# Memory-query projection of each SSM group moved to the two-bank hi/lo GEMM, with its evacuation split between the Scalar and Vector engines

A Trainium2 kernel in raw Bass, reviewed for correctness before it was run.

## The reference

~~~python
import math
import jax, jax.numpy as jnp
from jax import lax
import numpy as np
D_MODEL = 1024
BATCH = 1
SEQ = 256
DEPTH = 1
ATTN_HEADS = 8
ATTN_HEAD_DIM = D_MODEL // ATTN_HEADS
ATTN_WIDTH = ATTN_HEADS * ATTN_HEAD_DIM
MOBA_BLOCK = 256
MOBA_TOPK = 3
MOBA_Q_CHUNK = 32
REL_BUCKETS = 32
REL_MAX_DIST = 1024
SSM_INNER = 2 * D_MODEL
SSM_HEAD_DIM = 64
SSM_HEADS = SSM_INNER // SSM_HEAD_DIM
SSM_GROUPS = 4
SSM_HEADS_PER_GROUP = SSM_HEADS // SSM_GROUPS
SSM_STATE = 128
SSM_CONV = 4
SSM_CHUNK = 256
SSM_CONV_DIM = SSM_INNER + 2 * SSM_GROUPS * SSM_STATE
MEM_LEN = 256
MEM_HEADS = 4
MEM_HEAD_DIM = D_MODEL // MEM_HEADS
MEM_WIDTH = MEM_HEADS * MEM_HEAD_DIM
N_BRANCHES = 3
FFN_HIDDEN = ((8 * D_MODEL // 3 + 255) // 256) * 256
FFN_CONV = 3
NORM_EPS = 1e-6
IN_SIZES = (ATTN_WIDTH, ATTN_WIDTH, ATTN_WIDTH, SSM_INNER, SSM_CONV_DIM, SSM_HEADS, MEM_WIDTH, N_BRANCHES * D_MODEL)
IN_WIDTH = ATTN_WIDTH * 3 + SSM_INNER + SSM_CONV_DIM + SSM_HEADS + MEM_WIDTH + N_BRANCHES * D_MODEL
kernel_name = 'hybrid_moba_ssd_memory_gated_block'
def rms_norm(x, g):
    xf = x.astype(jnp.float32)
    y = xf * lax.rsqrt(jnp.mean(xf * xf, axis=-1, keepdims=True) + NORM_EPS)
    return (y * g.astype(jnp.float32)).astype(x.dtype)
def gated_group_rms_norm(y, z, g):
    v = y.astype(jnp.float32) * jax.nn.silu(z.astype(jnp.float32))
    shp = v.shape
    v = v.reshape(shp[:-1] + (SSM_GROUPS, shp[-1] // SSM_GROUPS))
    v = v * lax.rsqrt(jnp.mean(v * v, axis=-1, keepdims=True) + NORM_EPS)
    return (v.reshape(shp) * g.astype(jnp.float32)).astype(z.dtype)
def causal_dwconv(x, w, b):
    k_w, c = w.shape
    y = lax.conv_general_dilated(x, w[:, None, :].astype(x.dtype), window_strides=(1,),
                                 padding=[(k_w - 1, 0)], dimension_numbers=('NWC', 'WIO', 'NWC'),
                                 feature_group_count=c)
    return y + b.astype(x.dtype)
def t5_bucket(dist):
    n = jnp.maximum(dist, 0)
    max_exact = REL_BUCKETS // 2
    nf = jnp.maximum(n, max_exact).astype(jnp.float32)
    large = max_exact + (jnp.log(nf / max_exact) / math.log(REL_MAX_DIST / max_exact)
                         * (REL_BUCKETS - max_exact)).astype(jnp.int32)
    large = jnp.minimum(large, REL_BUCKETS - 1)
    return jnp.where(n < max_exact, n, large)
def moba_attention(q, k, v, rel_bias):
    bsz, s_len, n_h, d_h = q.shape
    nb = -(-s_len // MOBA_BLOCK)
    s_pad = nb * MOBA_BLOCK
    pad = s_pad - s_len
    q, k, v = [jnp.pad(t, ((0, 0), (0, pad), (0, 0), (0, 0))).transpose(0, 2, 1, 3) for t in (q, k, v)]
    kb = k.reshape(bsz, n_h, nb, MOBA_BLOCK, d_h)
    vb = v.reshape(bsz, n_h, nb, MOBA_BLOCK, d_h)
    k_mean = jnp.mean(kb.astype(jnp.float32), axis=3)
    q_blk = jnp.arange(s_pad) // MOBA_BLOCK
    gate = jnp.einsum('bhsd,bhnd->bhsn', q.astype(jnp.float32), k_mean)
    fully_past = jnp.arange(nb)[None, :] < q_blk[:, None]
    gate = jnp.where(fully_past, gate, -jnp.inf)
    topk = min(MOBA_TOPK, nb)
    _, sel = lax.top_k(gate, topk)
    scale = d_h ** -0.5
    bias_tab = rel_bias.T
    b_idx = jnp.arange(bsz)[:, None, None]
    h_idx = jnp.arange(n_h)[None, :, None]
    j = jnp.arange(MOBA_BLOCK)
    def one_chunk(ci):
        start = ci * MOBA_Q_CHUNK
        q_c = lax.dynamic_slice_in_dim(q, start, MOBA_Q_CHUNK, axis=2).astype(jnp.float32) * scale
        sel_c = lax.dynamic_slice_in_dim(sel, start, MOBA_Q_CHUNK, axis=2)
        qpos = start + jnp.arange(MOBA_Q_CHUNK)
        own = start // MOBA_BLOCK
        valid = jnp.arange(topk) < own
        sel_flat = sel_c.reshape(bsz, n_h, MOBA_Q_CHUNK * topk)
        k_sel = kb[b_idx, h_idx, sel_flat].reshape(bsz, n_h, MOBA_Q_CHUNK, topk, MOBA_BLOCK, d_h)
        v_sel = vb[b_idx, h_idx, sel_flat].reshape(bsz, n_h, MOBA_Q_CHUNK, topk, MOBA_BLOCK, d_h)
        k_own = lax.dynamic_index_in_dim(kb, own, axis=2, keepdims=False)
        v_own = lax.dynamic_index_in_dim(vb, own, axis=2, keepdims=False)
        dist_sel = qpos[:, None, None] - (sel_c[..., None] * MOBA_BLOCK + j)
        bias_sel = bias_tab[h_idx[..., None, None], t5_bucket(dist_sel)]
        s_sel = jnp.einsum('bhqd,bhqkjd->bhqkj', q_c, k_sel.astype(jnp.float32)) + bias_sel
        s_sel = jnp.where(valid[:, None], s_sel, -jnp.inf)
        dist_own = qpos[:, None] - (own * MOBA_BLOCK + j)[None, :]
        s_own = jnp.einsum('bhqd,bhjd->bhqj', q_c, k_own.astype(jnp.float32)) + bias_tab[:, t5_bucket(dist_own)]
        s_own = jnp.where(dist_own >= 0, s_own, -jnp.inf)
        s_all = jnp.concatenate([s_sel.reshape(bsz, n_h, MOBA_Q_CHUNK, topk * MOBA_BLOCK), s_own], axis=-1)
        p = jax.nn.softmax(s_all, axis=-1)
        p_sel = p[..., :topk * MOBA_BLOCK].reshape(bsz, n_h, MOBA_Q_CHUNK, topk, MOBA_BLOCK)
        p_own = p[..., topk * MOBA_BLOCK:]
        o = (jnp.einsum('bhqkj,bhqkjd->bhqd', p_sel, v_sel.astype(jnp.float32))
             + jnp.einsum('bhqj,bhjd->bhqd', p_own, v_own.astype(jnp.float32)))
        return o.astype(v.dtype)
    out = lax.map(one_chunk, jnp.arange(s_pad // MOBA_Q_CHUNK))
    out = out.transpose(1, 0, 3, 2, 4).reshape(bsz, s_pad, n_h * d_h)
    return out[:, :s_len]
def ssd_chunked_scan(xh, dt, a_neg, bm, cm, d_skip):
    bsz, s_len = xh.shape[:2]
    L = SSM_CHUNK
    nc = -(-s_len // L)
    pad = nc * L - s_len
    xf = xh.astype(jnp.float32)
    def chunks(t, tail):
        t = jnp.pad(t, [(0, 0), (0, pad)] + [(0, 0)] * (t.ndim - 2))
        return jnp.moveaxis(t.reshape((bsz, nc, L) + tail), 1, 0)
    x_c = chunks(xf * dt[..., None], (SSM_GROUPS, SSM_HEADS_PER_GROUP, SSM_HEAD_DIM))
    a_c = chunks(dt * a_neg, (SSM_GROUPS, SSM_HEADS_PER_GROUP))
    b_c = chunks(bm.astype(jnp.float32), (SSM_GROUPS, SSM_STATE))
    c_c = chunks(cm.astype(jnp.float32), (SSM_GROUPS, SSM_STATE))
    causal = jnp.tril(jnp.ones((L, L), dtype=bool))
    def step(state, inp):
        xc, ac, bc, cc = inp
        acs = jnp.cumsum(ac, axis=1)
        seg = acs[:, :, None] - acs[:, None, :]
        decay = jnp.exp(jnp.where(causal[None, :, :, None, None], seg, -jnp.inf))
        cb = jnp.einsum('blgn,bsgn->blsg', cc, bc)
        y_diag = jnp.einsum('blsg,blsgh,bsghp->blghp', cb, decay, xc)
        y_off = jnp.einsum('blgn,bghpn->blghp', cc, state) * jnp.exp(acs)[..., None]
        decay_end = jnp.exp(acs[:, -1:] - acs)
        new_state = (state * jnp.exp(acs[:, -1])[..., None, None]
                     + jnp.einsum('bsgn,bsgh,bsghp->bghpn', bc, decay_end, xc))
        return new_state, y_diag + y_off
    state0 = jnp.zeros((bsz, SSM_GROUPS, SSM_HEADS_PER_GROUP, SSM_HEAD_DIM, SSM_STATE), jnp.float32)
    _, ys = lax.scan(step, state0, (x_c, a_c, b_c, c_c))
    y = jnp.moveaxis(ys, 0, 1).reshape(bsz, nc * L, SSM_HEADS, SSM_HEAD_DIM)[:, :s_len]
    return y + d_skip.astype(jnp.float32)[:, None] * xf
def memory_cross_attention(qm, mem, mem_norm_g, w_mem_kv):
    bsz, s_len = qm.shape[:2]
    kv = rms_norm(mem, mem_norm_g) @ w_mem_kv
    km, vm = jnp.split(kv, 2, axis=-1)
    km = km.reshape(bsz, -1, MEM_HEADS, MEM_HEAD_DIM).astype(jnp.float32)
    vm = vm.reshape(bsz, -1, MEM_HEADS, MEM_HEAD_DIM).astype(jnp.float32)
    s = jnp.einsum('bshd,bmhd->bhsm', qm.astype(jnp.float32) * MEM_HEAD_DIM ** -0.5, km)
    p = jax.nn.softmax(s, axis=-1)
    o = jnp.einsum('bhsm,bmhd->bshd', p, vm)
    return o.reshape(bsz, s_len, MEM_WIDTH).astype(qm.dtype)
def hybrid_layer(h, mem, rel_bias, mix_norm_g, w_in, b_gate, ssm_conv_w, ssm_conv_b, ssm_dt_bias,
                 ssm_A_log, ssm_D, ssm_norm_g, mem_norm_g, w_mem_kv, w_br_attn, w_br_ssm, w_br_mem,
                 w_out, ffn_norm_g, w_ffn_up, ffn_conv_w, ffn_conv_b, w_ffn_down):
    bsz, s_len, _ = h.shape
    u = rms_norm(h, mix_norm_g)
    proj = u @ w_in
    split_points = []
    acc = 0
    for sz in IN_SIZES[:-1]:
        acc += sz
        split_points.append(acc)
    q, k, v, z, xbc, dt_raw, qm, gate_logits = jnp.split(proj, split_points, axis=-1)
    hs = (bsz, s_len, ATTN_HEADS, ATTN_HEAD_DIM)
    o_attn = moba_attention(q.reshape(hs), k.reshape(hs), v.reshape(hs), rel_bias)
    xbc = jax.nn.silu(causal_dwconv(xbc, ssm_conv_w, ssm_conv_b))
    xs, bm, cm = jnp.split(xbc, [SSM_INNER, SSM_INNER + SSM_GROUPS * SSM_STATE], axis=-1)
    dt = jax.nn.softplus(dt_raw.astype(jnp.float32) + ssm_dt_bias.astype(jnp.float32))
    a_neg = -jnp.exp(ssm_A_log.astype(jnp.float32))
    y = ssd_chunked_scan(xs.reshape(bsz, s_len, SSM_HEADS, SSM_HEAD_DIM), dt, a_neg,
                         bm.reshape(bsz, s_len, SSM_GROUPS, SSM_STATE),
                         cm.reshape(bsz, s_len, SSM_GROUPS, SSM_STATE), ssm_D)
    o_ssm = gated_group_rms_norm(y.reshape(bsz, s_len, SSM_INNER), z, ssm_norm_g)
    o_mem = memory_cross_attention(qm.reshape(bsz, s_len, MEM_HEADS, MEM_HEAD_DIM), mem, mem_norm_g, w_mem_kv)
    gates = jax.nn.sigmoid((gate_logits + b_gate).reshape(bsz, s_len, N_BRANCHES, D_MODEL))
    merged = (gates[:, :, 0] * (o_attn @ w_br_attn) + gates[:, :, 1] * (o_ssm @ w_br_ssm)
              + gates[:, :, 2] * (o_mem @ w_br_mem))
    h = h + merged @ w_out
    hid = causal_dwconv(rms_norm(h, ffn_norm_g) @ w_ffn_up, ffn_conv_w, ffn_conv_b)
    g_ff, up = jnp.split(hid, 2, axis=-1)
    return h + (jax.nn.silu(g_ff) * up) @ w_ffn_down
def setup_inputs(seed: int = 0) -> dict:
    key = jax.random.key(seed)
    ks = jax.random.split(key, 24)
    f32 = jnp.float32
    def nrm(k, shape, scale):
        return jax.random.normal(k, shape, f32) * scale
    L = DEPTH
    D = D_MODEL
    F2 = 2 * FFN_HIDDEN
    dt0 = jnp.exp(jax.random.uniform(ks[8], (L, SSM_HEADS), f32, math.log(1e-3), math.log(1e-1)))
    return {
        'x': nrm(ks[0], (BATCH, SEQ, D), 1.0),
        'mem': nrm(ks[1], (BATCH, MEM_LEN, D), 1.0),
        'rel_bias': nrm(ks[2], (REL_BUCKETS, ATTN_HEADS), 0.3),
        'mix_norm_g': 1.0 + nrm(ks[3], (L, D), 0.05),
        'w_in': nrm(ks[4], (L, D, IN_WIDTH), D ** -0.5),
        'b_gate': nrm(ks[5], (L, N_BRANCHES * D), 0.1),
        'ssm_conv_w': nrm(ks[6], (L, SSM_CONV, SSM_CONV_DIM), SSM_CONV ** -0.5),
        'ssm_conv_b': nrm(ks[7], (L, SSM_CONV_DIM), 0.02),
        'ssm_dt_bias': dt0 + jnp.log(-jnp.expm1(-dt0)),
        'ssm_A_log': jnp.log(jax.random.uniform(ks[9], (L, SSM_HEADS), f32, 1.0, 16.0)),
        'ssm_D': 1.0 + nrm(ks[10], (L, SSM_HEADS), 0.1),
        'ssm_norm_g': 1.0 + nrm(ks[11], (L, SSM_INNER), 0.05),
        'mem_norm_g': 1.0 + nrm(ks[12], (L, D), 0.05),
        'w_mem_kv': nrm(ks[13], (L, D, 2 * MEM_WIDTH), D ** -0.5),
        'w_br_attn': nrm(ks[14], (L, ATTN_WIDTH, D), ATTN_WIDTH ** -0.5),
        'w_br_ssm': nrm(ks[15], (L, SSM_INNER, D), SSM_INNER ** -0.5),
        'w_br_mem': nrm(ks[16], (L, MEM_WIDTH, D), MEM_WIDTH ** -0.5),
        'w_out': nrm(ks[17], (L, D, D), D ** -0.5),
        'ffn_norm_g': 1.0 + nrm(ks[18], (L, D), 0.05),
        'w_ffn_up': nrm(ks[19], (L, D, F2), D ** -0.5),
        'ffn_conv_w': nrm(ks[20], (L, FFN_CONV, F2), FFN_CONV ** -0.5),
        'ffn_conv_b': nrm(ks[21], (L, F2), 0.02),
        'w_ffn_down': nrm(ks[22], (L, FFN_HIDDEN, D), FFN_HIDDEN ** -0.5),
        'final_norm_g': 1.0 + nrm(ks[23], (D,), 0.05),
    }
def reference(x, mem, rel_bias, mix_norm_g, w_in, b_gate, ssm_conv_w, ssm_conv_b, ssm_dt_bias, ssm_A_log,
              ssm_D, ssm_norm_g, mem_norm_g, w_mem_kv, w_br_attn, w_br_ssm, w_br_mem, w_out, ffn_norm_g,
              w_ffn_up, ffn_conv_w, ffn_conv_b, w_ffn_down, final_norm_g):
    h = x
    for l in range(DEPTH):
        h = hybrid_layer(h, mem, rel_bias, mix_norm_g[l], w_in[l], b_gate[l], ssm_conv_w[l], ssm_conv_b[l],
                         ssm_dt_bias[l], ssm_A_log[l], ssm_D[l], ssm_norm_g[l], mem_norm_g[l], w_mem_kv[l],
                         w_br_attn[l], w_br_ssm[l], w_br_mem[l], w_out[l], ffn_norm_g[l], w_ffn_up[l],
                         ffn_conv_w[l], ffn_conv_b[l], w_ffn_down[l])
    return rms_norm(h, final_norm_g)
_drawn_inputs = setup_inputs
def setup_inputs(seed=0):
    import zlib
    import numpy as np
    out = dict(_drawn_inputs(seed))
    spreads = {}
    factors = {'b_gate': 2.681,
     'ssm_conv_b': 12.764,
     'mem_norm_g': 8.0,
     'ffn_conv_b': 11.756,
     'rel_bias': 7.014,
     'ssm_D': 4.634,
     'ssm_norm_g': 7.461,
     'ffn_norm_g': 4.865}
    for name, (base, spread) in spreads.items():
        noise = np.random.default_rng([zlib.crc32(name.encode()), seed]).standard_normal(out[name].shape)
        drawn = base * np.exp(spread * noise) if base else spread * noise
        out[name] = __import__('jax').numpy.asarray(drawn.astype(out[name].dtype))
    for name, factor in factors.items():
        out[name] = (out[name] * factor).astype(out[name].dtype)
    return out
~~~

## The kernel before

This version passed the check below.

Parts that the change does not touch are left out, as marked.

~~~python
import numpy as np
import concourse.bass as bass
from concourse import mybir
F32 = mybir.dt.float32
F32R = mybir.dt.float32r
ALU = mybir.AluOpType
ACT = mybir.ActivationFunctionType
AX = mybir.AxisListType.X
P = 128
KB = 1024
EPS = 1e-6
MASKED = -1e30
D = 1024
T = 256
NT = T // P
KT = D // P
HEADS, DH = 8, 128
BUCKETS, MAX_DIST = 32, 1024
SSM = 2 * D
SHD = 64
SHEADS = SSM // SHD
GROUPS, STATE = 4, 128
HPG = SHEADS // GROUPS
GC = SSM // GROUPS
GT = GC // P
TAPS = 4
CONV_T = (SSM + 2 * GROUPS * STATE) // P
MHEADS, MDH = 4, 256
FFN = 2816
FTAPS = 3
FT = FFN // P
F_STEPS = FFN // 256
QC, KC, VC = 0, D, 2 * D
ZC = 3 * D
XC = ZC + SSM
BC = XC + SSM
CC = BC + GROUPS * STATE
DTC = CC + GROUPS * STATE
QMC = DTC + SHEADS
GATEC = QMC + D
SLOTS = 3
Q = 32
CW = 256
CHUNK = KT * CW
RW = 2 * CW
HK = KT // 2
K_BANKS = (0, 1)
V_BANKS, G1_BANKS, OUT_BANKS, H_BANKS = (2, 5), (0, 7), ((2, 3), (6, 7)), (4, 5, 0, 3)
SUM_BANKS, GATE_BANKS = (0, 1), (6, 7)
Y_PARTS = ((0, 0, 512, 4), (0, 512, 512, 5), (1, 0, 512, 6), (1, 512, 256, 1), (1, 768, 256, 3))
Y_STAT = (6, 7, 8, 9, 0)
X_HALVES = ((4, 0), (5, 0), (6, 0), (7, 0), (1, 0), (2, 0), (3, 0), (4, T))
SSM_BANKS = SUM_BANKS, (2, 3)
LAG = 2 * P - 1
BIAS_W = 3 * P
RA, RB, RC, RD, RE, RF, RG = 0, 8, 12, 16, 20, 24, 26
RL = RG + F_STEPS - 2
MERGE = [(half, kind, kh) for half in range(2) for kind, n in (("ssm", 4), ("gate0", 2), ("attn", 2), ("gate2", 2),
                                                               ("mem", 2)) for kh in range(n)]
MIDDLE = len(MERGE) // 2 + 1
LAST = {"ssm": 3, "gate0": 1, "attn": 1, "gate2": 1, "mem": 1}
DT_STEPS = 15
ATANH = (0.6666666663487307, 0.4000001361856799, 0.2857015771328347, 0.22267825103576466, 0.1743618998736301, 0.20882213339364528)
def constants():
    p, c = np.arange(P)[:, None], np.arange(P)[None, :]
    upper = (c >= p).astype(np.float32)
    ones = np.ones((P, P), np.float32)
    square = np.concatenate([np.eye(P, dtype=np.float32), upper, ones, upper, ones], axis=1)
    dist = LAG - np.arange(BIAS_W)
    n = np.maximum(dist, 0)
    half = BUCKETS // 2
    far = np.maximum(n, half).astype(np.float32)
# ... lines 73 to 79 left out
def build(nc, x, mem, w_in, b_gate, w_mem_kv, w_br_attn, w_br_ssm, w_br_mem, w_out, w_ffn_up, w_ffn_down,
# ... lines 81 to 107 left out
    R = 100
# ... lines 109 to 192 left out
    ps = nc.alloc_psum_tensor("ps", [P, 8, 512], F32)
    acs_d = nc.dram_tensor("acs_d", (SHEADS, T), F32, kind="Internal").ap()
    group_d = nc.dram_tensor("group_d", (GROUPS, T), F32, kind="Internal").ap()
    factor_d = nc.dram_tensor("factor_d", (GROUPS, T), F32, kind="Internal").ap()
    m_factor_d = nc.dram_tensor("m_factor_d", (T,), F32, kind="Internal").ap()
    bias_once = nc.dram_tensor("bias_once", (HEADS, BIAS_W), F32, kind="Internal").ap()
    bias_d = nc.dram_tensor("bias_d", (HEADS, P, BIAS_W), F32, kind="Internal").ap()
# ... lines 200 to 246 left out
    def load(sp, r, s, w, col):
        sp.wait_ge(lo_ready[s], r + 1)
        src = w[:, bass.ds(col, CW)].rearrange("(k p) n -> p k n", p=P)
        dst = w_raw[:, s, :].rearrange("p (k n) -> p k n", k=KT)
        for half in (slice(KT // 2, KT), slice(0, KT // 2)):
            sp.dma_start(dst[:, half, :], src[:, half, :]).then_inc(loaded[s], 16)
    def load_bc(sp, r, g):
        sp.wait_ge(lo_ready[0], r + 1)
        dst = w_raw[:, 0, :].rearrange("p (k n) -> p k n", k=KT)
        for j, col in enumerate((BC, CC)):
            src = w_in[0][:, bass.ds(col + STATE * g, STATE)].rearrange("(k p) n -> p k n", p=P)
            sp.dma_start(dst[:, :, j * P:(j + 1) * P], src).then_inc(loaded[0], 16)
    def load_wide(sp, r, s, w, n):
        sp.wait_ge(lo_ready[s], r + 1)
        half, kh = n
        src = w[kh * HK * P:(kh + 1) * HK * P, half:half + RW].rearrange("(k p) n -> p k n", p=P)
# ... lines 263 to 265 left out
    def load_down(sp, r, s, f):
        sp.wait_ge(lo_ready[s], r + 1)
        src = w_ffn_down[0][bass.ds(2 * P * f, 2 * P), :].rearrange("(k p) n -> p k n", p=P)
        dst = w_raw[:, s, :].rearrange("p (k n) -> p k n", k=2)
        for k in range(2):
            sp.dma_start(dst[:, k, :], src[:, k, :]).then_inc(loaded[s], 16)
    def split_hi(act, r, s, first=False):
        act.wait_ge(loaded[s], 32 * (r + 1) if s > 1 else 32 * r)
        if not first:
            act.wait_ge(gemm_done[s], r)
        act.activation(w_hi[:, s, :], w_raw[:, s, :], ACT.Copy).then_inc(hi_ready[s], 1)
    def split_lo(dve, r, s):
        dve.wait_ge(hi_ready[s], r + 1)
        dve.tensor_tensor(w_lo[:, s, :], w_raw[:, s, :], w_hi[:, s, :].bitcast(F32),
                          ALU.subtract).then_inc(lo_ready[s], 1)
    def gemm_cols(pe, r, s, hi, lo, k0=0, banks=None, free=None, start=True, stop=True, tiles=None, between=None):
        pe.wait_ge(lo_ready[s], r + 2)
        for b in [s] if free is None else free:
            pe.wait_ge(bank_free[b], r + 1)
# ... lines 285 to 289 left out
        mm.then_inc(gemm_done[s], 1)
    def cols_part(pe, s, j, ks, o, hi, lo, k0=0, start=True, stop=True, tiles=None, **kw):
        for k in ks:
            if tiles is not None:
# ... lines 294 to 297 left out
        return mm
    def gemm_both(pe, s, banks, both, other=None):
        for j in range(2):
            if other is not None and j:
# ... lines 302 to 317 left out
    def gemm_wide(pe, r, kh, hi, lo):
        pe.wait_ge(lo_ready[2], r + 2)
        if kh == 0:
            pe.wait_ge(bank_free[2], r + 1)
# ... lines 322 to 336 left out
                       bank < 4 and k == 0, False, skip_group_check=True)
        return mm
    def open_bank(pe, b):
        z = zero_s[:].bitcast(mybir.dt.bfloat16)
        pe.matmul(ps[:, b, :].rearrange("p (a n) -> p a n", n=P), z, z.unsqueeze(1).to_broadcast([P, 4, P]),
                  start=True, stop=False, skip_group_check=True)
    def keep_warm(pe, n):
        z = zero_s[:].bitcast(mybir.dt.bfloat16)
        for _ in range(n):
            pe.matmul(ps[:, 3, :].rearrange("p (a n) -> p a n", n=P), z, z.unsqueeze(1).to_broadcast([P, 4, P]),
                      start=True, stop=True)
    def turn(pe, src, k, t, bank):
        o = (k % 2) * T + t * P
        return pe.transpose(ps[:, bank, o:o + P], src[:, t, k * P:(k + 1) * P], ident)
    def x_half(k):
        bank, at = X_HALVES[k]
        return ps[:, bank, at:at + T]
    def part_of(w, j):
        return w[:, 0, :].rearrange("p (k n) -> p k n", k=KT)[:, :, j * P:(j + 1) * P]
    def halfcols(n):
        return slice(n % 2 * (D // 2), (n % 2 + 1) * (D // 2))
    def q_banks(i):
        return (6, 7) if i else (3, 4)
    def part_pair(banks, n):
        return ps[:, banks[0]:banks[1] + 1, n * T:(n + 1) * T]
    def attend_bank(n):
        return (0, 0, 2, 6)[n - 1]
    def halves(b):
        return ps[:, b, :].rearrange("p (a n) -> p a n", a=2)
    def on_all(v, n):
        return v.rearrange("(a d) -> a d", a=1).to_broadcast([P, n])
    def rows(v):
        return v.rearrange("(c p) -> c p", p=P)
    def conv_tile(s, j, g):
        return GROUPS * GT + GROUPS * j + g if s == 0 else GT * g + 2 * (s - 1) + j
    with nc.Block() as block:
        @block.sync
        def _(sp):
            wi = w_in[0]
            x_tiles = x[0].rearrange("(t p) d -> p t d", p=P)
            sp.dma_start(x_nat[:, 0, 0:D], x_tiles[:, 0, :]).then_inc(x_in[0], 16)
            sp.dma_start(x_nat[:, 1, 0:D], x_tiles[:, 1, :]).then_inc(x_in[1], 16)
            sp.dma_start(cols_mix[:], mix_cols).then_inc(gain_in, 16)
            sp.dma_start(sq[:, 0:P], square[:, 0:P]).then_inc(const_in, 16)
            sp.dma_start(bias_s[0:BUCKETS + 1, :], bias_cols).then_inc(relb_in, 16)
            first_b, first_c = (wi[:, col:col + STATE].rearrange("(k p) n -> p k n", p=P) for col in (BC, CC))
            slot = w_raw[:, 0, :].rearrange("p (k n) -> p k n", k=KT)
            for n, ks in enumerate((slice(0, KT // 2), slice(KT // 2, KT))):
                sp.dma_start(slot[:, ks, 0:P], first_b[:, ks, :]).then_inc(first_in[n], 16)
# ... lines 386 to 488 left out
        def _(pe):
# ... lines 490 to 500 left out
            def turn_x(t, ks):
                for k in ks:
                    pe.wait_ge(x_scaled, 1 + t + (k >= HK) * t)
                    mm = pe.transpose(x_half(k)[:, t * P:(t + 1) * P], x_nat[:, t, k * P:(k + 1) * P], ident)
                    if t:
                        mm.then_inc(x_turned, 1)
            def first_part(n, j, ks, tiles=None):
                pe.wait_ge(first_lo, n)
                return cols_part(pe, 0, j, ks, ps[:, 0, j * T:(j + 1) * T], tok_hi, tok_lo, start=False, stop=False,
# ... lines 510 to 536 left out
            gemm_cols(pe, 0, 2, tok_hi, tok_lo)
            def decay_sums():
                pe.wait_ge(masks_in, 16)
                pe.wait_ge(dt_step, DT_STEPS)
                pe.matmul(ps[:, 7, 0:SHEADS], tri_wide[:, 0:P], da_s[:, 0, :], start=True, stop=True)
                pe.matmul(ps[:, 7, SHEADS:2 * SHEADS], tri_wide[:, P:2 * P], da_s[:, 0, :], start=True, stop=False)
                pe.matmul(ps[:, 7, SHEADS:2 * SHEADS], tri_wide[:, 0:P], da_s[:, 1, :], start=False, stop=True)
                row = ps[0:2 * SHEADS, 7, T:T + P]
                pe.matmul(row[0:SHEADS], da_s[:, 0, :], tri_wide[:, 0:P], start=True, stop=True)
                pe.matmul(row[SHEADS:2 * SHEADS], da_s[:, 0, :], tri_wide[:, P:2 * P], start=True, stop=False)
                pe.matmul(row[SHEADS:2 * SHEADS], da_s[:, 1, :], tri_wide[:, 0:P], start=False,
                          stop=True).then_inc(acs_mm, 1)
            def rest_of_group(g, between=None):
                r = 2 * g + 1
                gemm_cols(pe, r, 0, tok_hi, tok_lo, between=between)
                gemm_cols(pe, r, 1, tok_hi, tok_lo)
                pe.wait_ge(conv_done, 3 * g + 3)
                for t in range(NT):
                    for c in range(GT):
                        mm = pe.transpose(ps[:, 3 + t, c * P:(c + 1) * P], conv_o[:, 2 + c, t * P:(t + 1) * P], ident)
                mm.then_inc(xg_turned, 1)
                pe.matmul(ps[:, 5, 0:T], conv_o[:, 0, 0:P], conv_o[:, 1, :], start=True, stop=True)
                pe.matmul(ps[:, 5, T:T + P], conv_o[:, 0, P:T], conv_o[:, 1, P:T], start=True,
                          stop=True).then_inc(cb_mm, 1)
                gemm_cols(pe, r, 2, tok_hi, tok_lo)
            def scan(n):
                pe.wait_ge(xdt_ready, 2 * n)
                pe.wait_ge(decay_cb, n)
                for h in range(HPG):
                    half, c = SHD * (h % 2), h // 2
                    o = ps[half:half + SHD, 6 + c // 2, (c % 2) * T:(c % 2 + 1) * T]
                    pe.matmul(o, x_dt[:, 0, h * SHD:(h + 1) * SHD], decay[:, h, 0:T], start=True, stop=False)
                    mm = pe.matmul(o[:, P:T], x_dt[:, 1, h * SHD:(h + 1) * SHD], decay[:, h, T:T + P], start=False,
                                   stop=True)
                mm.then_inc(y_mm, 1)
            rest_of_group(0, decay_sums)
            with pe.Fori(1, GROUPS) as g:
                gemm_cols(pe, 2 * g, 0, tok_hi, tok_lo)
                gemm_cols(pe, 2 * g, 1, tok_hi, tok_lo)
                gemm_cols(pe, 2 * g, 2, tok_hi, tok_lo)
                scan(g)
                rest_of_group(g)
            def scores(i):
                pe.wait_ge(bank_free[0], RB + 2 + i)
                pe.wait_ge(bank_free[1], RB + 2 + i)
                pe.wait_ge(pt_ready, 2 * i)
                for a in range(2):
                    pe.matmul(ps[:, 3 + a, 0:P], q_t[:, a, 0:P], k_t[:, a, 0:P], start=True, stop=True)
                    mm = pe.matmul(ps[:, 3 + a, P:3 * P], q_t[:, a, P:T], k_t[:, a, :], start=True, stop=True)
# ... lines 586 to 603 left out
            def keys(i):
                pe.wait_ge(lo_ready[0], RB + i + 2)
                pe.wait_ge(bank_free[0], RB + i + 1)
                if i == 0:
                    pe.wait_ge(bank_free[1], RB + 1)
                if i == 1:
                    pe.wait_ge(y_step, GT * GROUPS)
                if i > 2:
                    pe.wait_ge(oa_lo_s, i - 2)
                gemm_both(pe, 0, K_BANKS, tok)
            def queries(i):
                pe.wait_ge(lo_ready[1], RB + i + 2)
                pe.wait_ge(bank_free[1], RB + i + 1)
                if i == 0:
# ... lines 618 to 642 left out
            def gate1_part(i):
                pe.wait_ge(lo_ready[0], RC + i + 2)
                if i % 2 == 0:
                    pe.wait_ge(bank_free[0], RC + i + 1)
# ... lines 647 to 788 left out
            def down(r, s, n, hi, lo, first=False):
                pe.wait_ge(hid_lo_s, n)
                pe.wait_ge(lo_ready[s], r + 2)
                down_part(pe, s, 0, hi, lo, first)
                down_part(pe, s, 1, hi, lo, first).then_inc(gemm_done[s], 1)
# ... lines 794 to 808 left out
            pe.wait_ge(hid_lo_s, F_STEPS)
            pe.wait_ge(lo_ready[0], RL + 3)
            for n in range(len(Y_PARTS)):
                down_end(pe, n).then_inc(down_done, 1)
        @block.scalar
        def _(act):
# ... lines 815 to 822 left out
            def first_split(j, n, done):
                act.wait_ge((second_in if j else first_in)[n], 16)
                act.activation(part_of(w_hi, j)[:, halves_k[n]], part_of(w_raw, j)[:, halves_k[n]],
                               ACT.Copy).then_inc(done, 1)
            def tokens_hi(ks):
                for k in ks:
                    act.wait_ge(x_turned, k + 1)
                    act.activation(tok_hi[:, k, :], x_half(k), ACT.Copy, scale=cols_mix[:, k:k + 1]).then_inc(x_hi, 1)
            first_split(0, 0, first_hi)
            first_split(0, 1, first_hi)
# ... lines 833 to 837 left out
            act.wait_ge(dtw_in, 16)
            act.activation(wdt_both[:, :, 0:SHEADS], wdt_raw[:], ACT.Copy).then_inc(wdt_hi_s, 1)
            for n, done in ((0, first_hi), (1, hi_ready[1])):
                ks = slice(n * CHUNK // 2, (n + 1) * CHUNK // 2)
                act.wait_ge(third_in[n], 16)
                act.activation(w_hi[:, 1, ks], w_raw[:, 1, ks], ACT.Copy).then_inc(done, 1)
            split_hi(act, 0, 2, first=True)
            act.wait_ge(params_in, 16)
            act.activation(a_neg[:], dt_rows[:, 1, :], ACT.Exp).then_inc(a_exp, 1)
            act.wait_ge(dt_mm, 1)
            act.activation(dt_raw[0:2 * SHEADS, :], ps[0:2 * SHEADS, 4, 0:T], ACT.Copy).then_inc(dt_copied, 1)
            def load_acs(g):
                act.dma_start(acs_b[:, bass.ds(HPG * g, HPG), :], acs_d[bass.ds(HPG * g, HPG), :].rearrange(
                    "(a h) t -> a h t", a=1).to_broadcast([P, HPG, T])).then_inc(acs_in, 16)
            def group(g, first=False, last=False):
                r = 2 * g
                for s in range(SLOTS):
# ... lines 855 to 857 left out
                    for j in range(2):
                        c = conv_tile(s, j, g)
                        act.activation(conv_a[:, s, j, :], ps[:, s, j * T:(j + 1) * T], ACT.Identity,
                                       bias=cols_conv[:, TAPS, bass.ds(c, 1)],
                                       scale=cols_conv[:, TAPS - 1, bass.ds(c, 1)])
                    act.activation(pad_x[:, s, :, TAPS - 1:], halves(s), ACT.Copy).then_inc(bank_free[s], 1)
                    if first and s == 0:
                        act.wait_ge(dt_step, 2)
                        act.activation(dt_w[2][:], dt_w[1][:], ACT.Exp).then_inc(dt_exp, 1)
                    split_hi(act, r + 1, s)
                    if first and s == 2:
                        act.wait_ge(acs_mm, 1)
                        act.activation(acs_s[:].rearrange("p t h -> p (t h)"), ps[:, 7, 0:NT * SHEADS],
                                       ACT.Copy).then_inc(acs_ready, 1)
                        act.activation(acs_row[0:2 * SHEADS, :], ps[0:2 * SHEADS, 7, T:T + P],
                                       ACT.Copy).then_inc(acs_ready, 1)
                        act.wait_ge(acs_ready, 2)
                        for t in range(NT):
# ... lines 876 to 878 left out
                    act.activation(tanh_a[:, s], conv_a[:, s], ACT.Tanh).then_inc(conv_tanh, 1)
                if not first:
                    exponents(g, 0, range(0, HPG // 2))
                    if not last:
                        load_acs(g + 1)
                for s in range(2):
                    act.wait_ge(gemm_done[s], r + 2)
                    act.wait_ge(conv_done, 3 * g + s + 1)
                    act.activation(tanh_a[:, s], halves(s), ACT.Tanh, scale=0.5).then_inc(z_tanh, 1)
                    split_hi(act, r + 2, s)
                    if first:
                        if s == 0:
                            act.wait_ge(acs_out, 16 * NT)
                            load_acs(0)
                        for t in range(NT) if s else ():
                            exponents(g, t, range(HPG))
                            if t == 0:
                                load_acs(1)
                    elif s == 0:
                        exponents(g, 0, range(HPG // 2, HPG))
                    else:
                        squares(g)
                        exponents(g, 1, range(HPG))
                act.wait_ge(gemm_done[2], r + 2)
                act.activation(qm[:, bass.ds(2 * g, 2), :], halves(2), ACT.Copy).then_inc(bank_free[2], 1)
                split_hi(act, r + 2, 2)
                act.wait_ge(seg_ready, 2 * g + 2)
                act.activation(decay[:], decay[:], ACT.Exp, scale=-1.0).then_inc(decay_ready, 1)
            def exponents(g, t, heads):
                act.wait_ge(acs_in, 16 * g + 16)
                if heads[0] == 0 and t == 0:
                    act.wait_ge(y_mm, g)
                c, first = ((slice(0, T), 0), (slice(T, T + P), P))[t]
                for h in heads:
                    at = bass.ds(HPG * g + h, 1)
                    a = act.activation(decay[:, h, c], acs_b[:, at, first:T].squeeze(1), ACT.Relu,
                                       bias=acs_s[:, t, at], scale=-1.0)
                if heads[-1] == HPG - 1:
                    a.then_inc(seg_ready, 1)
            def squares(n):
                act.wait_ge(v_ready, n)
                act.wait_ge(sq_step, 2 * n - 2)
                act.activation(sq_v[:], v_ssm[:, bass.ds(GT * n - GT, GT), :], ACT.Square).then_inc(squared, 1)
            group(0, first=True)
            with act.Fori(1, GROUPS - 1) as g:
                group(g)
            group(GROUPS - 1, last=True)
            def attended_hi(n):
                act.wait_ge(o_mm, n)
                act.activation(oa_hi[:, 2 * n - 2:2 * n, :], halves(attend_bank(n)), ACT.Copy).then_inc(oa_hi_s, 1)
            def heads(i, first=False):
                r = RB + i
                act.wait_ge(gemm_done[0], r + 1)
                act.activation(k_t[:], part_pair(K_BANKS, 1), ACT.Copy).then_inc(low_part, 1)
                split_hi(act, r + 1, 0)
                act.wait_ge(gemm_done[1], r + 1)
                act.activation(q_t[:], part_pair(q_banks(i), 1), ACT.Copy, scale=DH ** -0.5).then_inc(low_part, 1)
                if i > 1:
                    attended_hi(i - 1)
                if not first:
                    act.wait_ge(p_turned, 2 * i - 1)
                    act.activation(prob_t[:, 0, :], ps[:, 3, 0:3 * P], ACT.Copy).then_inc(pt_ready, 1)
                split_hi(act, r + 1, 1)
                if first:
# ... lines 943 to 946 left out
                if i % 2:
                    act.wait_ge(gemm_done[2], r + 1)
                    for t in range(NT):
                        act.activation(v_t[:, t, :], ps[:, V_BANKS[t], :], ACT.Copy).then_inc(bank_free[2], 1)
                split_hi(act, r + 1, 2)
                act.wait_ge(s_neg, i + 1)
# ... lines 953 to 961 left out
            def mem_high(j):
                act.wait_ge(m_scaled, j + 1)
                act.activation(me_hi[:, 2 * j:2 * j + 2, :], mem_x[:, 2 * j:2 * j + 2, :], ACT.Copy).then_inc(m_hi, 1)
            squares(GROUPS)
            act.wait_ge(m_factor_moved, 16)
# ... lines 967 to 983 left out
            def mem_attended_hi(n):
                act.wait_ge(mo_mm, n)
                act.activation(om_hi[:, 2 * n - 2:2 * n, :], halves(6), ACT.Copy).then_inc(om_hi_s, 1)
            def mem_head(i, first=False):
                r = RC + i
                act.wait_ge(bank_free[2], RB + 1)
                if not first:
                    act.wait_ge(ms_mm, i)
                act.activation(qm_hi[:], qm[:, 2 * i:2 * i + 2, :], ACT.Copy).then_inc(qm_hi_s, 1)
                if first:
                    attended_hi(3)
                    act.wait_ge(p_turned, 7)
                    act.activation(prob_t[:, 0, :], ps[:, 3, 0:3 * P], ACT.Copy).then_inc(pt_ready, 1)
                    act.wait_ge(p_turned, 8)
                    act.wait_ge(group_kept, 48)
                    act.dma_start(rstd_g[:], factor_d.unsqueeze(0).to_broadcast([P, GROUPS, T])).then_inc(rstd_g_in, 16)
                else:
# ... lines 1001 to 1004 left out
                    act.wait_ge(mp_turned, i)
                    act.activation(mprob_hi[:], halves(4), ACT.Copy).then_inc(mpt_hi_s, 1)
                split_hi(act, r + 1, 0)
                act.wait_ge(gemm_done[1], r + 1)
                act.activation(km_hi[:], halves(1), ACT.Copy).then_inc(km_hi_s, 1)
                split_hi(act, r + 1, 1)
                if i % 2:
                    act.wait_ge(bank_free[0], r + 2)
                    at = g1[:, :, RW * (i // 2):RW * (i // 2 + 1)]
                    act.activation(at, at, ACT.Tanh, scale=0.5).then_inc(gate_tanh_s, 1)
                act.wait_ge(norm_step, GT * i + GT)
                act.activation(os_hi[:, bass.ds(GT * i, GT), :], o_tmp[:], ACT.Copy).then_inc(os_hi_s, 1)
                if i % 2:
                    act.wait_ge(gemm_done[2], r + 1)
                    for t in range(NT):
                        act.activation(vm_hi[:, t, :], ps[:, V_BANKS[t], :], ACT.Copy).then_inc(vm_hi_s, 1)
                act.wait_ge(ms_neg, i + 1)
                for t in range(NT):
# ... lines 1023 to 1114 left out
        def _(dve):
            dve.memset(zero_s[:], 0.0).then_inc(zeros_set, 1)
            for s in range(SLOTS):
                dve.memset(pad_x[:, s, 0, 0:TAPS - 1], 0.0).then_inc(lo_ready[s], 1)
                dve.memset(pad_x[:, s, 1, 0:TAPS - 1], 0.0).then_inc(bank_free[s], 1)
            dve.memset(pow_c[:], -0.5).then_inc(small_set, 1)
# ... lines 1121 to 1133 left out
            def tokens_lo(ks):
                for k in ks:
                    dve.wait_ge(x_hi, k + 1)
                    dve.scalar_tensor_tensor(tok_lo[:, k, :], x_half(k), cols_mix[:, k:k + 1],
                                             tok_hi[:, k, :].bitcast(F32), ALU.mult, ALU.subtract).then_inc(x_lo, 1)
            dve.wait_ge(first_hi, 1)
            first_split_lo(0, 0, first_lo)
# ... lines 1141 to 1148 left out
            dve.wait_ge(first_lo, 4)
            dve.memset(pad_x[:, 0, 1, 0:TAPS - 1], 0.0).then_inc(lo_ready[0], 1)
            dve.wait_ge(wdt_hi_s, 1)
            dve.tensor_tensor(wdt_both[:, :, SHEADS:2 * SHEADS], wdt_raw[:], wdt_both[:, :, 0:SHEADS].bitcast(F32),
                              ALU.subtract).then_inc(wdt_lo_s, 1)
            dve.tensor_tensor(fold[0:2 * SHEADS, :], ident[0:2 * SHEADS, 0:SHEADS],
                              ident[0:2 * SHEADS, SHEADS:2 * SHEADS], ALU.add).then_inc(fold_set, 1)
            for n, ready, done in ((0, (first_hi, 4), first_lo), (1, (hi_ready[1], 1), lo_ready[1])):
                ks = slice(n * CHUNK // 2, (n + 1) * CHUNK // 2)
# ... lines 1158 to 1160 left out
            dve.wait_ge(params_in, 16)
            dve.tensor_scalar(cols_conv, cols_conv, 0.5, None, ALU.mult).then_inc(params_ready, 1)
            dve.tensor_scalar(cols_up[:, :, 0:FT], cols_up[:, :, 0:FT], 0.5, None, ALU.mult).then_inc(params_ready, 1)
            v, m, e, s_, q, p = dt_w
            steps = [0]
# ... lines 1166 to 1189 left out
            def scan_out(n):
                dve.wait_ge(y_mm, n)
                for c in range(GT):
                    dve.scalar_tensor_tensor(y_sum[:, c, :], conv_o[:, 2 + c, :],
                                             cols_skip[:, bass.ds(GT * n - GT + c, 1)],
                                             ps[:, 6 + c // 2, (c % 2) * T:(c % 2 + 1) * T], ALU.mult,
                                             ALU.add).then_inc(y_step, 1)
                dve.wait_ge(y_step, GT * n)
                dve.scalar_tensor_tensor(v_ssm[:, bass.ds(GT * n - GT, GT), :], z_act[:], 0.5, y_sum[:], ALU.mult,
                                         ALU.mult).then_inc(v_ready, 1)
            def group(g, first=False):
                r = 2 * g
                def convolve(s):
                    dve.wait_ge(bank_free[s], r + 2)
                    for tap in range(TAPS - 1):
                        for j in range(2):
# ... lines 1206 to 1208 left out
                            dve.scalar_tensor_tensor(
                                conv_a[:, s, j, :], pad_x[:, s, j, tap:tap + T],
                                cols_conv[:, tap, bass.ds(conv_tile(s, j, g), 1)], conv_a[:, s, j, :], ALU.mult,
                                ALU.add).then_inc(conv_step, 1)
                def activate(s):
                    dve.wait_ge(conv_tanh, 3 * g + s + 1)
# ... lines 1215 to 1223 left out
                if first:
                    softplus_rest()
                activate(0)
                convolve(1)
                split_lo(dve, r + 1, 1)
                if first:
                    activate(1)
                convolve(2)
                split_lo(dve, r + 1, 2)
                if not first:
                    scan_out(g)
                    dve.wait_ge(v_ready, g)
                    activate(1)
                activate(2)
                silu_z(0)
                silu_z(1)
                dve.wait_ge(xg_turned, g + 1)
                for t in range(NT):
                    dve.tensor_tensor(x_dt[:, t, :].rearrange("p (h n) -> p h n", n=SHD),
                                      ps[:, 3 + t, :].rearrange("p (h n) -> p h n", n=SHD),
                                      dt_s[:, t, bass.ds(HPG * g, HPG)].unsqueeze(2).to_broadcast([P, HPG, SHD]),
                                      ALU.mult).then_inc(xdt_ready, 1)
                dve.wait_ge(cb_mm, g + 1)
                dve.tensor_tensor(cb[:], ps[:, 5, 0:3 * P], cb_mask, ALU.mult).then_inc(cb_masked, 1)
                split_lo(dve, r + 2, 2)
                dve.wait_ge(cb_masked, g + 1)
                dve.wait_ge(decay_ready, g + 1)
                dve.tensor_tensor(decay[:], decay[:], cb[:].unsqueeze(1).to_broadcast([P, HPG, 3 * P]),
                                  ALU.mult).then_inc(decay_cb, 1)
                if not first:
                    sum_squares(g)
            def sum_squares(n):
                dve.wait_ge(squared, n)
                dve.tensor_tensor(sq_h[:], sq_v[:, 0:2, :], sq_v[:, 2:4, :], ALU.add).then_inc(sq_step, 1)
                dve.wait_ge(sq_step, 2 * n - 1)
                dve.tensor_tensor(sq_g[:, bass.ds(n - 1, 1), :], sq_h[:, 0:1, :], sq_h[:, 1:2, :],
                                  ALU.add).then_inc(sq_step, 1)
            split_lo(dve, 0, 2)
            softplus_first()
            group(0, first=True)
            with dve.Fori(1, GROUPS) as g:
                group(g)
            def mem_scale(j):
                for k in (2 * j, 2 * j + 1):
                    ins = dve.scalar_tensor_tensor(mem_x[:, k, :], mem_x[:, k, :],
                                                   cols_gate[:, 3 * KT + k:3 * KT + k + 1], m_factor[:], ALU.mult,
                                                   ALU.mult)
                ins.then_inc(m_scaled, 1)
            def mem_low(j):
                dve.wait_ge(m_hi, j + 1)
                two = slice(2 * j, 2 * j + 2)
                dve.tensor_tensor(me_lo[:, two, :], mem_x[:, two, :], me_hi[:, two, :].bitcast(F32),
                                  ALU.subtract).then_inc(m_lo, 2)
            def attended_lo(n):
                dve.wait_ge(oa_hi_s, n)
                two = slice(2 * n - 2, 2 * n)
                dve.tensor_tensor(oa_lo[:, two, :], halves(attend_bank(n)), oa_hi[:, two, :].bitcast(F32),
                                  ALU.subtract).then_inc(oa_lo_s, 1)
            def heads(i, first=False):
                r = RB + i
                dve.wait_ge(low_part, 2 * i + 1)
                dve.tensor_tensor(k_t[:], part_pair(K_BANKS, 0), k_t[:], ALU.add).then_inc(bank_free[0], 1)
                split_lo(dve, r + 1, 0)
                dve.wait_ge(low_part, 2 * i + 2)
                dve.scalar_tensor_tensor(q_t[:], part_pair(q_banks(i), 0), DH ** -0.5, q_t[:], ALU.mult,
                                         ALU.add).then_inc(bank_free[1], 1)
                if i > 1:
                    attended_lo(i - 1)
                if not first:
                    dve.wait_ge(p_turned, 2 * i)
                    dve.tensor_copy(prob_t[:, 1, :], ps[:, 4, 0:3 * P]).then_inc(pt_ready, 1)
                split_lo(dve, r + 1, 1)
                if first:
                    scan_out(GROUPS)
                    dve.wait_ge(bias_in, 32)
                    dve.wait_ge(v_ready, GROUPS)
                if i == 1:
                    dve.wait_ge(group_mm, 1)
                    dve.tensor_scalar(group_s[:], ps[:, 7, 0:T], 1.0 / GC, EPS, ALU.mult, ALU.add).then_inc(group_var, 1)
                dve.wait_ge(s_mm, i + 1)
                dve.tensor_tensor(prob[:], ps[:, 3:5, 0:3 * P], bias_t[:, bass.ds(2 * i, 2), :],
                                  ALU.add).then_inc(s_biased, 1)
                dve.wait_ge(s_biased, i + 1)
                dve.tensor_reduce(soft[:, 0, 0:2], prob[:, :, 0:P], AX, ALU.max).then_inc(s_max, 1)
                dve.tensor_reduce(soft[:, 0, 2:4], prob[:, :, P:3 * P], AX, ALU.max).then_inc(s_max, 1)
                dve.wait_ge(s_max, 2 * i + 2)
                dve.tensor_scalar(soft[:, 1, :], soft[:, 0, :], -1.0, None, ALU.mult).then_inc(s_neg, 1)
                if i == 1:
                    dve.wait_ge(m_factor_moved, 32)
# ... lines 1313 to 1332 left out
            def low(bank, hi, lo, ready, n, done):
                dve.wait_ge(ready, n)
                dve.tensor_tensor(lo[:], halves(bank), hi[:].bitcast(F32), ALU.subtract).then_inc(done, 1)
            def mem_attended_lo(n):
                dve.wait_ge(om_hi_s, n)
# ... lines 1338 to 1340 left out
            def mem_head(i, first=False):
                r = RC + i
                dve.wait_ge(qm_hi_s, i + 1)
                dve.tensor_tensor(qm_lo[:], qm[:, 2 * i:2 * i + 2, :], qm_hi[:].bitcast(F32), ALU.subtract).then_inc(
                    qm_low, 1)
                if i == 1:
# ... lines 1347 to 1351 left out
                if i % 2:
                    dve.wait_ge(gemm_done[0], r + 1)
                    dve.wait_ge(*((bias_in, 48), (bias_g1_in, 16))[i // 2])
                    for t in range(NT):
                        dve.tensor_tensor(g1[:, t, RW * (i // 2):RW * (i // 2 + 1)], ps[:, G1_BANKS[t], :],
                                          bias_g1[i // 2][:], ALU.add).then_inc(bank_free[0], 1)
                split_lo(dve, r + 1, 0)
                if first:
# ... lines 1360 to 1380 left out
                dve.wait_ge(ms_mm, i + 1)
                dve.tensor_reduce(msoft[:, 0, :], halves(3), AX, ALU.max).then_inc(ms_max, 1)
                dve.wait_ge(ms_max, i + 1)
                dve.tensor_scalar(msoft[:, 1, :], msoft[:, 0, :], -(MDH ** -0.5), None, ALU.mult).then_inc(ms_neg, 1)
                dve.wait_ge(mp_exp, 2 * i + 2)
                dve.reciprocal(msoft[:, 3, :], msoft[:, 2, :]).then_inc(mp_rec, 1)
# ... lines 1387 to 1396 left out
            def merge_out(n):
# ... lines 1398 to 1403 left out
                if kind == "ssm":
                    dve.wait_ge(gate_tanh_s, 2)
                    for t in range(NT):
                        dve.scalar_tensor_tensor(merged[:, t, cols], g1[:, t, cols], 1.0, ps[:, SSM_BANKS[half][t], :],
                                                 ALU.add, ALU.mult).then_inc(sums_out, 1)
                elif kind in ("gate0", "gate2"):
                    j = int(kind == "gate2")
                    dve.wait_ge(bias_in, 80)
                    dve.wait_ge(sums_out, 6 * half + 4 * j)
                    for t in range(NT):
                        dve.tensor_tensor(gate_t[:, t, :], ps[:, GATE_BANKS[t], :], bias_g02[j][:, cols],
                                          ALU.add).then_inc(gates_out, 1)
                else:
                    j = int(kind == "mem")
# ... lines 1418 to 1593 left out
_INS = ("x", "mem", "rel_bias", "w_in", "b_gate", "w_mem_kv", "w_br_attn", "w_br_ssm", "w_br_mem", "w_out",
# ... lines 1595 to 1597 left out
def kernel(**inputs):
# ... lines 1599 to 1612 left out
    aps = [nc.dram_tensor(n, a.shape, mybir.dt.from_np(a.dtype), kind="ExternalInput").ap() for n, a in arrays.items()]
    out = nc.dram_tensor("out", (1, T, D), F32, kind="ExternalOutput").ap()
# ... lines 1615 to 1618 left out
~~~

## The change

The memory queries of each group were built by `gemm_cols` in bank 2 alone and copied out by the Scalar engine. They now use `gemm_both`, which streams the high and low token parts together as one wide moving operand, with one bank per 128-column half (`QM_BANKS = (2, 6)`). The Scalar engine copies the low part into `qm` and the Vector engine adds the high part, as the key and query heads already do. `low_part` is extended by one count per group, and `part_pair` gains a stride so that the two banks need not be adjacent.

~~~diff
--- before.py
+++ after.py
@@ -44,8 +44,9 @@
 CHUNK = KT * CW
 RW = 2 * CW
 HK = KT // 2
 K_BANKS = (0, 1)
+QM_BANKS = (2, 6)
 V_BANKS, G1_BANKS, OUT_BANKS, H_BANKS = (2, 5), (0, 7), ((2, 3), (6, 7)), (4, 5, 0, 3)
 SUM_BANKS, GATE_BANKS = (0, 1), (6, 7)
 Y_PARTS = ((0, 0, 512, 4), (0, 512, 512, 5), (1, 0, 512, 6), (1, 512, 256, 1), (1, 768, 256, 3))
 Y_STAT = (6, 7, 8, 9, 0)
@@ -357,9 +358,9 @@
         return slice(n % 2 * (D // 2), (n % 2 + 1) * (D // 2))
     def q_banks(i):
         return (6, 7) if i else (3, 4)
     def part_pair(banks, n):
-        return ps[:, banks[0]:banks[1] + 1, n * T:(n + 1) * T]
+        return ps[:, banks[0]:banks[1] + 1:banks[1] - banks[0], n * T:(n + 1) * T]
     def attend_bank(n):
         return (0, 0, 2, 6)[n - 1]
     def halves(b):
         return ps[:, b, :].rearrange("p (a n) -> p a n", a=2)
@@ -557,9 +558,13 @@
                 mm.then_inc(xg_turned, 1)
                 pe.matmul(ps[:, 5, 0:T], conv_o[:, 0, 0:P], conv_o[:, 1, :], start=True, stop=True)
                 pe.matmul(ps[:, 5, T:T + P], conv_o[:, 0, P:T], conv_o[:, 1, P:T], start=True,
                           stop=True).then_inc(cb_mm, 1)
-                gemm_cols(pe, r, 2, tok_hi, tok_lo)
+                pe.wait_ge(lo_ready[2], r + 2)
+                pe.wait_ge(bank_free[2], r + 1)
+                if between is None:
+                    pe.wait_ge(y_step, GT * g)
+                gemm_both(pe, 2, QM_BANKS, tok)
             def scan(n):
                 pe.wait_ge(xdt_ready, 2 * n)
                 pe.wait_ge(decay_cb, n)
                 for h in range(HPG):
@@ -899,9 +904,9 @@
                     else:
                         squares(g)
                         exponents(g, 1, range(HPG))
                 act.wait_ge(gemm_done[2], r + 2)
-                act.activation(qm[:, bass.ds(2 * g, 2), :], halves(2), ACT.Copy).then_inc(bank_free[2], 1)
+                act.activation(qm[:, bass.ds(2 * g, 2), :], part_pair(QM_BANKS, 1), ACT.Copy).then_inc(low_part, 1)
                 split_hi(act, r + 2, 2)
                 act.wait_ge(seg_ready, 2 * g + 2)
                 act.activation(decay[:], decay[:], ACT.Exp, scale=-1.0).then_inc(decay_ready, 1)
             def exponents(g, t, heads):
@@ -1244,8 +1249,11 @@
                                       dt_s[:, t, bass.ds(HPG * g, HPG)].unsqueeze(2).to_broadcast([P, HPG, SHD]),
                                       ALU.mult).then_inc(xdt_ready, 1)
                 dve.wait_ge(cb_mm, g + 1)
                 dve.tensor_tensor(cb[:], ps[:, 5, 0:3 * P], cb_mask, ALU.mult).then_inc(cb_masked, 1)
+                dve.wait_ge(low_part, g + 1)
+                queries = qm[:, bass.ds(2 * g, 2), :]
+                dve.tensor_tensor(queries, part_pair(QM_BANKS, 0), queries, ALU.add).then_inc(bank_free[2], 1)
                 split_lo(dve, r + 2, 2)
                 dve.wait_ge(cb_masked, g + 1)
                 dve.wait_ge(decay_ready, g + 1)
                 dve.tensor_tensor(decay[:], decay[:], cb[:].unsqueeze(1).to_broadcast([P, HPG, 3 * P]),
@@ -1280,12 +1288,12 @@
                 dve.tensor_tensor(oa_lo[:, two, :], halves(attend_bank(n)), oa_hi[:, two, :].bitcast(F32),
                                   ALU.subtract).then_inc(oa_lo_s, 1)
             def heads(i, first=False):
                 r = RB + i
-                dve.wait_ge(low_part, 2 * i + 1)
+                dve.wait_ge(low_part, GROUPS + 2 * i + 1)
                 dve.tensor_tensor(k_t[:], part_pair(K_BANKS, 0), k_t[:], ALU.add).then_inc(bank_free[0], 1)
                 split_lo(dve, r + 1, 0)
-                dve.wait_ge(low_part, 2 * i + 2)
+                dve.wait_ge(low_part, GROUPS + 2 * i + 2)
                 dve.scalar_tensor_tensor(q_t[:], part_pair(q_banks(i), 0), DH ** -0.5, q_t[:], ALU.mult,
                                          ALU.add).then_inc(bank_free[1], 1)
                 if i > 1:
                     attended_lo(i - 1)
~~~

## The check

The check is the build for the chip, then a run in the instruction-level simulator with its race detector on. The run must end, and the outputs must be finite and agree with the reference within bounds. The ways it can end:

A. it passes
B. a data race: two accesses to the same memory (SBUF, PSUM or DRAM) that nothing orders, a PSUM bank conflict among them
C. a semaphore race: a wait that different increments can meet, or an increment or clear that is not ordered with a wait and can change what the wait sees
D. deadlock or hang: instructions wait on each other for ever, whether the build finds the cycle, the simulator stops, or the run times out
E. NaN or inf turns up in an output or on the way
F. wrong values: finite, but they differ from the reference by more than the check allows
G. a read of memory that was never written or still holds another tile's data, or an access out of bounds
H. the build refuses the kernel: no space, an operand or instruction that the hardware rules do not allow, or a check of the builder such as low-precision accumulation
I. the chip stops the program with an error

## The review, before the run

**Bank 6 against the scan.** This is the main new sharing. `scan(g)` writes banks 6 and 7, and `scan_out(g)` reads them on the Vector engine with four `y_step` increments. The new GEMM writes bank 6 only after `pe.wait_ge(y_step, GT * g)`, which is 4, 8 and 12 on trips 1 to 3, exactly the total after `scan_out(g)`.

Group 0 skips that wait because `between` is `decay_sums`. No scan has run by then, and `decay_sums` uses bank 7. Bank 6 earlier held an `X_HALVES` transpose. The transpose's two readers come earlier on their engines than the increments behind the waits on `bank_free[2]` (Scalar) and `lo_ready[2]` (Vector).

**Bank 6 back to the scan.** `scan(g+1)` follows `gemm_cols(pe, 2 * g, 2, ...)` of its own trip, which waits `bank_free[2]` at 2(g+1)+1. That value now comes from the Vector add of group g, which itself waited for the Scalar copy through `low_part`. The scan after the loop waits `decay_cb` at 4, which the Vector engine raises after the last add. Both readers are covered.

**`bank_free[2]` counts.** The memset gives 1. Each group adds one from the Scalar conv copy (2g+2) and one from the Vector add (2g+3). The PE waits are 2g+1 for the conv GEMM and 2g+2 for the query GEMM, and `convolve(2)` waits 2g+2. After four groups the count is 9, which matches `gemm_wide` at RB+1. The two incrementing engines alternate through `gemm_done[2]` and `low_part`, so no wait can be met by the wrong increment.

**`low_part` counts.** Only the Scalar engine increments it: once per group, then twice per head. The Vector waits are g+1, then `GROUPS + 2 * i + 1` and `GROUPS + 2 * i + 2`. Both old head waits are shifted by 4. No other visible wait uses this semaphore.

**`gemm_done[2]`.** `keys` calls `gemm_both` with no increment of its own, yet the Scalar engine then waits on `gemm_done[0]`. So `gemm_both` must increment the slot's semaphore once, as `gemm_cols` did. The explicit `lo_ready[2]` and `bank_free[2]` waits replace those inside `gemm_cols`.

**Deadlock.** The PE wait on `y_step` comes after `conv_done` at 3g+3, which the Vector engine raises after `scan_out(g)`. The Vector wait on `low_part` needs the query GEMM, whose inputs (`split_lo(dve, r + 1, 2)`, the conv copy, `scan_out`) are all earlier. Nothing the GEMM needs sits behind that wait.

**`qm` data.** The Scalar engine writes it, then the Vector engine updates it in place after `low_part`. The first later reader is `mem_head` on the Scalar engine, which already waits `bank_free[2]` at RB+1 = 9, so it sees finished sums. The Vector read for `qm_lo` follows through `qm_hi_s`.

**PSUM collisions.** The PSUM page of the Trainium skill forbids two engines on one bank × quadrant at once. During evacuation the PE moves on to banks 0 and 1, and after the last group to 3 and 4. The Vector engine may still read 3, 4 or 5. The exact pair is 2 and 6, so none of these overlap.

**Shapes and numerics.** `2:7:4` selects banks 2 and 6, giving [P, 2, T] on all operands. Old adjacent pairs keep step 1. The add has one PSUM input. The hi·hi, lo·hi and hi·lo products are kept and only the final addition moves, so precision is that of the key path.

**Least trusted place.** This is the stepped slice in `part_pair`. It must be accepted by the access-pattern builder, and the bank check must treat it as two banks rather than the span 2 to 6. With a span, `queries(0)` writing banks 3 and 4 would look unordered. Earlier code relies on interleaved strided regions of `w_raw` being told apart, which argues for exact tracking. The definition of `tok` is also out of sight, but `keys` already uses it beside `tok_hi` and `tok_lo`.

Chances: A 82%, B 6%, C 2%, D 2%, E 1%, F 2%, G 1%, H 4%, I 0%.

Forecast: A

## The result

The version passed the check.

## An earlier try

An earlier version of this change was refused by the build:

~~~text
AssertionError: activation free size mismatch: AP[0] has 512 elements per partition, AP[1] has 1280 elements per partition
  line 1623, in kernel: build(nc, *aps, out)
  line 818, in build: @block.scalar
  line 927, in _: group(0, first=True)
  line 908, in group: act.activation(qm[:, bass.ds(2 * g, 2), :], part_pair(QM_BANKS, 1), ACT.Copy).then_inc(low_part, 1)
~~~

From that version to this one:

~~~diff
--- before.py
+++ after.py
@@ -353,19 +353,19 @@
         bank, at = X_HALVES[k]
         return ps[:, bank, at:at + T]
     def part_of(w, j):
         return w[:, 0, :].rearrange("p (k n) -> p k n", k=KT)[:, :, j * P:(j + 1) * P]
     def halfcols(n):
         return slice(n % 2 * (D // 2), (n % 2 + 1) * (D // 2))
     def q_banks(i):
         return (6, 7) if i else (3, 4)
     def part_pair(banks, n):
-        return ps[:, banks[0]:banks[1] + 1, n * T:(n + 1) * T]
+        return ps[:, banks[0]:banks[1] + 1:banks[1] - banks[0], n * T:(n + 1) * T]
     def attend_bank(n):
         return (0, 0, 2, 6)[n - 1]
     def halves(b):
         return ps[:, b, :].rearrange("p (a n) -> p a n", a=2)
     def on_all(v, n):
         return v.rearrange("(a d) -> a d", a=1).to_broadcast([P, n])
     def rows(v):
         return v.rearrange("(c p) -> c p", p=P)
     def conv_tile(s, j, g):
~~~

## Which parts matter

Each of these was run through the same check:

- the change without its part at lines 561 to 561 (from `gemm_cols(pe, r, 2, tok_hi, tok_lo)`) of the kernel before: read memory that it had not written, or went out of bounds ("RuntimeError: Attempt to read data for psum tensor ps (id: 1) accessed memory that's partially uninitialized")
- the change without its part at lines 903 to 903 (from `act.activation(qm[:, bass.ds(2 * g, 2), :], halves(2), ACT.Copy).then_`) of the kernel before: deadlocked ("DeadlockException: Deadlock detected! / simulate(): machine quiescent with 18 timeline(s) still parked — deadlock: /   core 0 I-1068: parked on SemWait { wait: SyncWait { sync_type: semaphore, id: 108, ant_name: Some("lo_ready2"), wait_mode: sem_ge_reg, wait_value: None, wait_reg: Some("PE_tmp_963") }, receive_overhead_ns: 12 }")
- the change without its part at lines 1284 to 1287 (from `dve.wait_ge(low_part, 2 * i + 1)`) of the kernel before: failed with a data race ("PsumBankConflict: PSUM bank conflict (core 0): DVE READ(ps) and the earlier PE WRITE(ps) both use PSUM bank 0, partitions 0-31, and nothing orders them: the earlier instruction is PE instruction #1250 and engine DVE is only synchronized with PE instructions through #1234. Two engines may not access one 2048-byte PSUM bank within the same 32-partition quadrant at the same time, reads included and whether or not their bytes overlap (here partitions 0-127 on PE and 0-127 on DVE): the bank is one single-ported RAM per partition and the hardware does not arbi")

## Why

**The stepped pair.** `part_pair` now slices `banks[0]:banks[1] + 1:banks[1] - banks[0]`. For (2, 6) that is `2:7:4`, two banks of 256 columns, which matches the 512 elements of `qm[:, bass.ds(2 * g, 2), :]`. For (0, 1), (3, 4) and (6, 7) the step is 1, as before.

The earlier try decides this place. It kept the plain slice, so (2, 6) covered five banks, and the build refused 512 against 1280 elements per partition.

**Both banks must be filled.** The Scalar copy reads the second 256 columns of banks 2 and 6. With the old `gemm_cols(pe, r, 2, tok_hi, tok_lo)` kept, the run stopped on partially uninitialised `ps`. This fits the printed lines: `X_HALVES` puts only the first 256 columns of bank 6 to use, and in group 0 no scan has written the rest.

**The handover in the group.** The Scalar copy raises `low_part`. The Vector engine waits `g + 1`, adds the high half in place and raises `bank_free[2]`. The wait keeps the two engines' reads of banks 2 and 6 apart and orders the two writes of `qm`.

With the old Scalar line kept, nothing raises `low_part` during the groups. In Vector order the wait on `low_part` stands before `split_lo(dve, r + 2, 2)`, so that split never runs and the tensor engine parks on `lo_ready2`, as the tool printed.

With the change whole there is no cycle. `split_lo(dve, r + 2, 2)` already waited for `hi_ready[2]` from the `split_hi` that follows the copy on the Scalar engine, so the Vector engine already stood behind that copy.

**The shifted counts.** Four groups leave `low_part` at 4, so the head waits become `GROUPS + 2 * i + 1` and `GROUPS + 2 * i + 2`. Without the shift, `low_part >= 1` is already met at the first head. The run without it reported a Vector read of bank 0 unordered against a tensor-engine write, which fits the first `k_t` add.

**`bank_free[2]`.** One initial increment plus two per group gives 9, which is `RB + 1`. The second increment of each group now comes from the Vector engine. The Scalar conv copy of the next group reads the output of a GEMM that itself waits for that increment; the copy's own wait is on lines left out, and with it the order is fixed. `act.wait_ge(bank_free[2], RB + 1)` in `mem_head` therefore means that all of `qm` is finished.

**Bank 6 and the scan.** `scan_out(g)` reads bank 6, and `pe.wait_ge(y_step, GT * g)` holds the GEMM until its four increments are in. In the other direction, the next trip's slot 2 `gemm_cols` waits for the Vector add before `scan` runs.

The explicit `y_step` wait may be redundant. `conv_done` at `3 * g + 3` is awaited earlier, and `dve.wait_ge(v_ready, g)` stands before the last two `activate` calls. Dropping the wait was not run.

**Not settled.** Most of the body of `gemm_both` is left out. That it raises `gemm_done[2]` and keeps the same products is supported by `keys` using it and by the pass, not by printed lines. How much error margin the pass had is not shown.

## On a chip

No chip run is shown, so the result on trn2 is open. The PSUM page of the Trainium skill says accumulation bits persist from earlier kernels and that a group opened without the clearing flag adds onto what is there wherever the bit is set; the flags inside `gemm_both` are on lines left out, so that point rests on no printed code.

## The review in hindsight

The forecast of A was right. Much of its support was counting both shared semaphores to their ends: `low_part` to 4 before the heads, and `bank_free[2]` to 9, "which matches `gemm_wide` at RB+1". Two of the three runs with parts left out failed where the `low_part` chain was cut; the other, with the old GEMM, read memory that had not been written.

The doubt about the slice pointed at the right helper: the earlier try was refused over the operand that `part_pair` yields, though for its plain slice and not for a stepped one, which the build accepted. The bounding-span worry was closed only by analogy with `w_raw`; the pass settles it for this kernel.

There are two small flaws. "The hi·hi, lo·hi and hi·lo products are kept" is stated as fact although the body of `gemm_both` is not printed; `keys` supports it only by analogy. The review also noted that `conv_done` at 3g+3 follows `scan_out(g)`, but did not draw the consequence that the `y_step` wait may already be implied.

## What to carry to other kernels

When a semaphore gains increments earlier in a kernel, recount every later wait on it and add the increments now made before that wait; here the unshifted head waits were met too early and gave a PSUM bank conflict. When a buffer's evacuation is split between two engines, check that producer, first reader and second reader change together, since here leaving the producer at its old form gave an uninitialised read and leaving the first reader at its old form gave a deadlock. When a helper that slices a range of banks is given a pair that is not adjacent, count the elements per partition that the slice yields.
